# A change to a kernel

A Trainium2 kernel in raw Bass. Each change is traced through the code before it is run; then its result is given, and at the end why.

## The inputs

From the reference program:

~~~python
D_MODEL = 1024
BATCH = 1
SEQ = 256
DEPTH = 2
N_MIXERS = 2
N_GLA_LAYERS = (DEPTH + 1) // 2
N_SB_LAYERS = DEPTH // 2
D_FF = 2816
EPS = 1e-6
GLA_HEADS = 4
GLA_DK = D_MODEL // 2
GLA_DV = D_MODEL
GLA_HK = GLA_DK // GLA_HEADS
GLA_HV = GLA_DV // GLA_HEADS
GLA_GATE_RANK = 16
GLA_GATE_TAU = 16.0
GLA_CHUNK = 64
GLA_IN_COLS = GLA_DK + GLA_DK + GLA_DV + GLA_DV + GLA_GATE_RANK
SB_HEADS = 16
SB_HD = D_MODEL // SB_HEADS
SB_QBLOCK = 128
SB_IN_COLS = 3 * D_MODEL
DEPTH_2 = 1
N_META = 16
NORM_EPS = 1e-6
SSM_WIDTH = D_MODEL // 2
SSM_GROUP = 16
SSM_GROUPS = SSM_WIDTH // SSM_GROUP
SSM_STATE = 64
ML_WIDTH = D_MODEL
ML_HEADS = 4
ML_HEAD_DIM = ML_WIDTH // ML_HEADS
ML_CHUNK = 64
ML_CONV = 4
ML_QKV_BLOCK = 4
PEER_HEADS = 8
PEER_NKEYS = 128
PEER_EXPERTS = PEER_NKEYS * PEER_NKEYS
PEER_TOPK = 16
PEER_QDIM = 256
PEER_HALF = PEER_QDIM // 2
PEER_TOKEN_BLOCK = 256
IN_COLS = SSM_WIDTH + 2 * ML_WIDTH + 2 * D_MODEL
_drawn_inputs = setup_inputs
def setup_inputs(seed=0):
    out = dict(first_inputs(seed))
    for name, value in second_inputs(seed + 1).items():
        if name != "x":
            out[name + "_2"] = value
    return out
def setup_inputs(seed=0):
    import zlib
    import numpy as np
    out = dict(_drawn_inputs(seed))
    spreads = {}
    factors = {'ffn2_norm': 3.636,
     'gla_o_norm': 3.187,
     'ssm_a_re_2': 64.0,
     'ssm_a_im_2': 40.656,
     'ssm_log_dt_2': 42.64,
     'ssm_b_re_2': 51.456,
     'ssm_b_im_2': 51.44,
     'ssm_c_re_2': 53.32,
     'ssm_c_im_2': 53.64,
     'ssm_w_glu_2': 10.582,
     'ssm_b_glu_2': 178.587,
     'ml_conv_b_2': 3.092,
     'ml_norm_g_2': 4.697,
     'norm2_g_2': 5.113,
     'final_norm_g_2': 21.953,
     'ml_skip_2': 3.249}
    for name, (base, spread) in spreads.items():
        noise = np.random.default_rng([zlib.crc32(name.encode()), seed]).standard_normal(out[name].shape)
        drawn = base * np.exp(spread * noise) if base else spread * noise
        out[name] = __import__('jax').numpy.asarray(drawn.astype(out[name].dtype))
    for name, factor in factors.items():
        out[name] = (out[name] * factor).astype(out[name].dtype)
    return out
~~~

## The kernel

This version passes the check below. Parts that the changes do not touch are left out, as marked.

~~~python
from contextlib import ExitStack
import numpy as np
import concourse.bass as bass
from concourse import mybir
F32 = mybir.dt.float32
BF16 = mybir.dt.bfloat16
F32R = mybir.dt.float32r
U32 = mybir.dt.uint32
ACT = mybir.ActivationFunctionType
ALU = mybir.AluOpType
AX_X = mybir.AxisListType.X
P = 128
D = 1024
DC = D // P
SEQ = 256
META = 16
TOK = SEQ + META
DFF = 2816
FT = DFF // P
GLA_H, GLA_K, GLA_V, GLA_RANK, GLA_C = 4, 128, 256, 16, 64
GLA_B = SEQ // GLA_C
# ... lines 22 to 27 stand in the diff
PE_SLOTS = 8
EPS = 1e-6
EXP_AND_LN = "natural_log_exp_and_others"
TWO_PI = 2 * np.pi
ROUND = 12582912.0
RAW = 6
SPLIT = 4
# ... lines 35 to 46 left out
AT, PACKETS = packet_plan()
SMALL = {}
# ... lines 49 to 56 left out
    SMALL[_name] = (_n, _width)
# ... lines 58 to 61 left out
class Counted:
    def __init__(self, sem):
        self.sem, self.n = sem, 0
    def __call__(self, ins):
        self.n += 1
        return ins.then_inc(self.sem, 1)
    def settle(self, eng):
        eng.wait_ge(self.sem, self.n)
# ... lines 70 to 84 left out
def spread(ap, n):
    return ap.unsqueeze(2).to_broadcast([ap.shape[0], ap.shape[1], n])
def bcast(ap, n):
    return ap.unsqueeze(1).to_broadcast([ap.shape[0], n, ap.shape[1]])
def raw_slot(k, n):
    return k.raw[:, n % RAW, :]
def parts_of(k, n):
    return k.split[:, n % SPLIT, 0, :], k.split[:, n % SPLIT, 1, :]
# ... lines 93 to 98 left out
def mm_packet(k, pe, n, out, t0=0, T=SEQ, kc=DC, col=0, width=128):
# ... lines 100 to 104 left out
def refill(k, act, n, i=None):
    m = n + SPLIT
    if i is None:
        if m >= PACKETS:
            return
        act.wait_ge(k.tile_done, n + 1)
        act.wait_ge(k.landed[m % RAW], 16 * (m // RAW + 1))
    else:
        act.wait_ge(k.tile_done, i * BODY + (n + 1))
        act.wait_ge(k.landed[m % RAW], i * (16 * BODY // RAW) + 16 * (m // RAW + 1))
    act.activation(parts_of(k, m)[0], raw_slot(k, m), ACT.Copy).then_inc(k.hi_done, 1)
def split(k, dve, c, src, t0=0, T=SEQ):
    k.dve(dve.tensor_copy(k.xs[:, 0, c, t0:t0 + T], src))
    k.dve.settle(dve)
    return dve.tensor_tensor(k.xs[:, 1, c, t0:t0 + T], src, k.xs[:, 0, c, t0:t0 + T].bitcast(F32), ALU.subtract)
def stage_end(k, eng, who):
    k.stage[who] += 1
    eng.drain().then_inc(k.stage_sem[who], 1)
# ... lines 123 to 132 stand in the diff
        return
    act.wait_ge(k.ss_ready, r + 1)
    act.activation(k.rms[:, 0:T], k.ps[:, 7, 0:T], ACT.Sqrt, bias=k.eps, scale=1.0 / D).then_inc(k.rms_ready, 1)
def norm_pe(k, pe, r, T=SEQ):
    for c in range(DC):
        if c % 4 == 0:
            pe.wait_ge(k.sq_ready, 2 * r + c // 4 + 1)
        last = pe.matmul(k.ps[:, 7, 0:T], k.ones, k.sq[:, c, 0:T], start=(c == 0), stop=(c == DC - 1))
    last.then_inc(k.ss_ready, 1)
def norm_low(k, dve, q, x, gain, T=SEQ, t0=0):
    for c in range(DC):
        g = k.small["gains"][:, gain * DC + c:gain * DC + c + 1]
        dve.wait_ge(k.xh_ready, DC * q + c + 1)
        dve.scalar_tensor_tensor(out=k.xs[:, 1, c, t0:t0 + T], in0=x[:, c, :], scalar=g,
                                 in1=k.xs[:, 0, c, t0:t0 + T].bitcast(F32), op0=ALU.mult, op1=ALU.subtract
                                 ).then_inc(k.xl_ready, 1)
def norm_rstd(k, dve, r, T=SEQ):
# ... lines 150 to 152 left out
def columns_pe(k, pe, q):
# ... lines 154 to 157 left out
    last.then_inc(k.col_ss, 1)
def columns_act(k, act, q):
    act.wait_ge(k.col_ss, q + 1)
    act.activation(k.rcol, k.ps[:, 5:7, 0], ACT.Sqrt, bias=k.eps, scale=1.0 / D).then_inc(k.col_rms, 1)
def columns_dve(k, dve, q, ready=None):
    dve.wait_ge(k.col_rms, q + 1)
# ... lines 164 to 166 left out
    else:
        dve.reciprocal(k.rcol, k.rcol).then_inc(ready, 1)
        dve.wait_ge(ready, 1)
class Tiles:
    def __init__(self, k, engs):
        self.k, self.engs, self.base = k, engs, (k.dve_tiles, k.act_tiles)
# ... lines 173 to 177 left out
    def wait_emptied(self, pe, n):
        if self.engs[n] == "D":
            pe.wait_ge(self.k.dve_emptied, self.base[0] + self.engs[:n + 1].count("D"))
        else:
            pe.wait_ge(self.k.act_emptied, self.base[1] + self.engs[:n + 1].count("A"))
# ... lines 183 to 194 stand in the diff
        k.dve(dve.memset(k.ones, 1.0))
        k.dve(dve.memset(k.one_col, 1.0))
        k.dve(dve.memset(k.neg_ones, -1.0))
        k.dve(dve.memset(k.zero_bf, 0.0))
        k.dve(dve.memset(k.ones_row, 1.0))
    @block.gpsimd
    def _(pool):
        k.pool(pool.memset(k.ident, 1.0))
        k.pool(pool.memset(k.keep_ge, 1.0))
        k.pool(pool.memset(k.keep_gt, 1.0))
        k.pool(pool.memset(k.neg_tri, -1.0))
        k.pool(pool.memset(k.head_row, 1.0))
        k.pool(pool.memset(k.block4, 1.0))
        k.pool(pool.iota(k.iota16, pattern=[[0, 16], [1, 16]], base=0, channel_multiplier=0,
                         allow_small_or_imprecise_dtypes=True))
        k.pool.settle(pool)
        k.pool(pool.affine_select(out=k.ident, in_=k.ident, compare_op=ALU.is_equal, fill=0.0, base=0,
                                  pattern=[[1, P]], channel_multiplier=-1))
        k.pool(pool.affine_select(out=k.keep_ge, in_=k.keep_ge, compare_op=ALU.is_ge, fill=0.0, base=0,
                                  pattern=[[1, P]], channel_multiplier=-1))
        k.pool(pool.affine_select(out=k.keep_gt, in_=k.keep_gt, compare_op=ALU.is_gt, fill=0.0, base=0,
                                  pattern=[[1, P]], channel_multiplier=-1))
        k.pool(pool.affine_select(out=k.neg_tri, in_=k.neg_tri, compare_op=ALU.is_ge, fill=0.0, base=0,
                                  pattern=[[-1, P]], channel_multiplier=1))
        k.pool(pool.affine_select(out=k.head_row, in_=k.head_row, compare_op=ALU.is_equal, fill=0.0, base=0,
                                  pattern=[[1, ML_H], [0, P]], channel_multiplier=-1))
        k.pool(pool.affine_select(out=k.block4, in_=k.block4, compare_op=ALU.is_ge, fill=0.0, base=0,
                                  pattern=[[-4, 32]], channel_multiplier=1))
        k.pool.settle(pool)
        k.pool(pool.affine_select(out=k.block4, in_=k.block4, compare_op=ALU.is_ge, fill=0.0, base=3,
                                  pattern=[[4, 32]], channel_multiplier=-1))
    @block.gpsimd
    def _(pool):
        pool.engine_nop().then_inc(k.consts_made, 1)
    for engine in (block.scalar, block.vector, block.tensor):
        engine(lambda e: e.wait_ge(k.consts_made, 1))
    all_end(k, block)
def all_end(k, block):
    block.scalar(lambda e: stage_end(k, e, "act"))
    block.vector(lambda e: stage_end(k, e, "dve"))
    block.tensor(lambda e: stage_end(k, e, "pe"))
# ... lines 236 to 243 stand in the diff
                sp.wait_ge(k.lo_done, (i - 1) * RAW + (s + 1))
                sp.dma_start(k.raw[:, s, :], wstream[bass.ds(i * RAW + s, 1)].rearrange("a p m -> p (a m)")
                             ).then_inc(k.landed[s], 16)
        for n in range(full * RAW, PACKETS):
            sp.wait_ge(k.lo_done, n - RAW + 1)
            sp.dma_start(k.raw[:, n % RAW, :], wstream[n]).then_inc(k.landed[n % RAW], 16)
def low_parts(k, block, first, last):
    @block.gpsimd
    def _(pool):
        def one(n, i=None):
            pool.wait_ge(k.hi_done, n + 1 if i is None else i * BODY + (n + 1))
            hi, lo = parts_of(k, n)
            pool.tensor_tensor(lo, raw_slot(k, n), hi.bitcast(F32), ALU.subtract).then_inc(k.lo_done, 1)
        turns = (last - first) // BODY
        if turns > 1:
            with pool.Fori(0, turns) as i:
                for j in range(BODY):
# ... lines 261 to 358 stand in the diff
    k.norms += 1
    k.early += 1
    gate_ps, up_ps = [k.ps[:, 4 + b, 0:SEQ] for b in range(2)], [k.ps[:, 6 + b, 0:SEQ] for b in range(2)]
    y = k.ps[:, 0:4, :]
# ... lines 363 to 369 stand in the diff
        refill(k, act, packet)
        one(0, base + 1)
        refill(k, act, packet + 1)
        refill(k, act, packet + 2)
        one(1, base + 2)
        refill(k, act, packet + 3)
        refill(k, act, packet + 4)
        with act.Fori(0, (FT - 2) // 4) as i:
            for j in range(4):
                n = packet + 5 + 3 * j
                refill(k, act, n, i)
                one(j % 2, i * 4 + (base + 3 + j))
                refill(k, act, n + 1, i)
                refill(k, act, n + 2, i)
        refill(k, act, packet + 3 * FT - 1)
    @block.vector
    def _(dve):
        norm_low(k, dve, e, x, gain)
        norm_rstd(k, dve, r)
        def one(b, f, n_gate, n_up, first=False):
            dve.wait_ge(k.tile_done, n_gate)
            if not first:
                dve.wait_ge(k.silu_ready, f - 2)
            dve.tensor_tensor(k.gate_t[:, b, :], gate_ps[b], k.rstd[:, 0:SEQ], ALU.mult).then_inc(k.gate_ready, 1)
            dve.wait_ge(k.tile_done, n_up)
            dve.wait_ge(k.silu_ready, f)
            h, hh, hl = k.gate_s[:, b, :], k.h[:, b, 0, :], k.h[:, b, 1, :]
            dve.tensor_tensor(h, h, up_ps[b], ALU.mult).then_inc(k.h_made, 1)
            dve.wait_ge(k.h_made, f)
            dve.tensor_copy(hh, h).then_inc(k.h_high, 1)
            dve.wait_ge(k.h_high, f)
            dve.tensor_tensor(hl, h, hh.bitcast(F32), ALU.subtract).then_inc(k.h_ready, 1)
        one(0, base + 1, packet + 1, packet + 2, first=True)
        one(1, base + 2, packet + 3, packet + 4, first=True)
        with dve.Fori(0, (FT - 2) // 4) as i:
            for j in range(4):
                n = packet + 5 + 3 * j
                one(j % 2, i * 4 + (base + 3 + j), i * BODY + (n + 1), i * BODY + (n + 2))
        dve.wait_ge(k.h_ready, base + FT)
# ... lines 409 to 421 stand in the diff
            pe.matmul(y[:, b, :], k.zero_bf[:, 0:P], k.zero_bf, start=True, stop=False, skip_group_check=True)
        def half(w, b, n, wait, first=False):
            pe.wait_ge(k.lo_done, wait)
            hi, lo = (p.rearrange("p (c m) -> p c m", c=DC) for p in parts_of(k, n))
            for c in range(DC):
                if first:
                    pe.wait_ge(k.xl_ready, DC * e + c + 1)
                last = matmul3(pe, (gate_ps, up_ps)[w][b], hi[:, c, :], lo[:, c, :],
                               k.xs[:, 0, c, 0:SEQ], k.xs[:, 1, c, 0:SEQ], c == 0, c == DC - 1)
            last.then_inc(k.tile_done, 1)
        def down(b, n, wait, f, stop=False):
            pe.wait_ge(k.h_ready, f)
            pe.wait_ge(k.lo_done, wait)
            hi, lo = parts_of(k, n)
            for c in range(DC):
                last = matmul3(pe, y[:, c // 2, (c % 2) * SEQ:(c % 2 + 1) * SEQ], hi[:, c * P:(c + 1) * P],
                               lo[:, c * P:(c + 1) * P], k.h[:, b, 0, :], k.h[:, b, 1, :], False, stop,
                               skip_group_check=True)
            last.then_inc(k.tile_done, 1)
        half(0, 0, packet, packet + 1, first=True)
        norm_pe(k, pe, r)
        half(1, 0, packet + 1, packet + 2)
        half(0, 1, packet + 2, packet + 3)
        pe.wait_ge(k.rms_ready, r + 1)
        half(1, 1, packet + 3, packet + 4)
        down(0, packet + 4, packet + 5, base + 1)
        with pe.Fori(0, (FT - 2) // 4) as i:
            for j in range(4):
                n = packet + 5 + 3 * j
                pe.wait_ge(k.h_ready, i * 4 + (base + 1 + j))
                half(0, j % 2, n, i * BODY + (n + 1))
                half(1, j % 2, n + 1, i * BODY + (n + 2))
# ... lines 454 to 460 stand in the diff
    def _(pe):
        for n in range(8):
            if n == 0:
                pe.wait_ge(ready, count)
            tiles.wait_free(pe, n)
            wait_packet(k, pe, packet + n)
            mm_packet(k, pe, packet + n, k.ps[:, n % 4, 0:SEQ]).then_inc(k.tile_done, 1)
    @block.scalar
    def _(act):
        for n in range(8):
            refill(k, act, packet + n)
    @block.vector
    def _(dve):
        for n in range(8):
# ... lines 475 to 481 stand in the diff
            free()
        wait_packet(k, pe, n0 + j)
        hi, lo = (p.rearrange("p (c m) -> p c m", c=2) for p in parts_of(k, n0 + j))
# ... lines 485 to 489 left out
        last.then_inc(k.tile_done, 1)
def gated_linear_attention(k, block, gain):
    x = k.x[:, :, META:TOK]
    sm, ps = k.small, k.ps
# ... lines 494 to 514 left out
    osq = k.arena.t[:, zb_at:zb_at + 2 * H * SEQ].rearrange("p (h t) -> p h t", h=H)
    rms = take(H, SEQ)
# ... lines 517 to 522 stand in the diff
        columns_act(k, act, cq)
        for n in range(3):
# ... lines 525 to 542 left out
        for n in range(8):
            refill(k, act, p0 + 16 + n)
            act.wait_ge(k.dve_emptied, tiles.base[0] + 13 + n)
# ... lines 546 to 554 left out
    def _(dve):
# ... lines 556 to 573 left out
        rstd = k.rstd[:, 0:SEQ]
        for n in range(4):
            dve.wait_ge(k.tile_done, p0 + n + 1)
# ... lines 577 to 638 left out
    def _(pe):
# ... lines 640 to 696 left out
        for h in range(H):
            pe.wait_ge(k.gla_sq, h + 1)
            if h == 0:
                for n in range(16, 20):
                    tiles.wait_emptied(pe, n)
# ... lines 702 to 708 left out
def stick_breaking(k, block, gain):
    x = k.x[:, :, META:TOK]
    ps = k.ps
# ... lines 712 to 720 left out
    tiles = Tiles(k, ["D"] * 20)
    p0 = AT["sb_in"]
    N3 = 3 * P
    diag = lambda a: a.rearrange("p (j t) -> p j t", j=3)[:, 0:3:2, :]
# ... lines 725 to 734 stand in the diff
                b = ps[:, 4 + h % 2, 0:N3]
                a = ab[:, h % 2, :]
                act.wait_ge(k.sb_z, h + 1)
                if h >= 2:
                    act.wait_ge(k.sb_sp, h - 1)
                k.act(act.activation(a, b, ACT.Abs))
                k.act.settle(act)
                k.act(act.activation(a, a, ACT.Exp, scale=-1.0))
                k.act.settle(act)
                act.activation(a, a, ACT.Ln, bias=k.one_col).then_inc(k.sb_ln, 1)
            if h >= 1:
                g = h - 1
                act.wait_ge(k.sb_log, g + 1)
                if g >= 2:
                    act.wait_ge(k.sb_av, g - 1)
# ... lines 750 to 755 stand in the diff
        rstd = k.rstd[:, 0:SEQ]
        for n in range(16):
            dve.wait_ge(k.tile_done, p0 + n + 1)
            if n < 8:
                i = dve.scalar_tensor_tensor(out=qs[:, n, :], in0=ps[:, n % 4, 0:SEQ], scalar=SB_D ** -0.5, in1=rstd,
                                             op0=ALU.mult, op1=ALU.mult)
# ... lines 762 to 772 stand in the diff
                if h >= 2:
                    dve.wait_ge(k.sb_log, h - 1)
                s = spl[:, h % 2, :]
                k.dve(dve.scalar_tensor_tensor(out=s, in0=ps[:, 4 + h % 2, 0:N3], scalar=0.0, in1=ab[:, h % 2, :],
                                               op0=ALU.max, op1=ALU.add))
# ... lines 778 to 785 left out
            if h >= 2 and (h - 2) % 2 == 1:
                g = h - 2
                dve.wait_ge(k.sb_av, g + 1)
                split(k, dve, g // 2, ps[:, 6 + (g // 2) % 2, 0:SEQ]).then_inc(k.mix_ready, 1)
    @block.tensor
    def _(pe):
        pe.wait_ge(k.xl_ready, DC * (e0 + 1))
        for n in range(16):
            tiles.wait_free(pe, n)
            wait_packet(k, pe, p0 + n)
            mm_packet(k, pe, p0 + n, ps[:, n % 4, 0:SEQ]).then_inc(k.tile_done, 1)
# ... lines 797 to 799 left out
        for half in range(2):
            def free():
                for t in range(2):
                    tiles.wait_free(pe, 16 + 2 * half + t)
            wide_packets(k, pe, p0 + 16 + 4 * half, (2 * half, 2 * half + 1), free)
        tiles.wait_emptied(pe, 19)
        pe.wait_ge(k.col_rms, cq + 1)
        for h in range(SB_H + 2):
# ... lines 808 to 824 left out
            if h >= 2:
                g = h - 2
                pe.wait_ge(k.sb_w, g + 1)
                if g >= 4 and g % 2 == 0:
                    pe.wait_ge(k.mix_ready, k.mixes + g // 2 - 1)
# ... lines 830 to 832 left out
                pe.matmul(b[:, 0:SEQ], v(0), w[:, g % 2, 0:SEQ], start=True, stop=False, skip_group_check=True)
                pe.matmul(b[:, P:SEQ], v(1), w[:, g % 2, SEQ:N3], start=False, stop=True, skip_group_check=True
                          ).then_inc(k.sb_av, 1)
    k.mixes += DC
# ... lines 837 to 842 stand in the diff
    block.scalar(lambda act: norm_act(k, act, r, x, None))
    block.tensor(lambda pe: norm_pe(k, pe, r))
    @block.vector
    def _(dve):
        norm_rstd(k, dve, r)
        for c in range(DC):
            g = k.small["gains"][:, gain * DC + c:gain * DC + c + 1]
            dve.scalar_tensor_tensor(out=x[:, c, :], in0=x[:, c, :], scalar=g, in1=k.rstd[:, 0:SEQ],
                                     op0=ALU.mult, op1=ALU.mult)
    all_end(k, block)
def input_and_states(k, block, gain):
    ps, sm = k.ps, k.small
# ... lines 855 to 862 left out
    bim = sm["b_im"].rearrange("p (j m) -> p j m", j=4)
    cre = sm["c_re"].rearrange("p (c m) -> p c m", c=S5_C)
    cim = sm["c_im"].rearrange("p (c m) -> p c m", c=S5_C)
    ec, es = k.s5_ec, k.s5_es
    p0, pg, po = AT["w_in"], AT["s5_glu"], AT["s5_out"]
    tiles = Tiles(k, ["D"] * 36)
    bank = (0, 1, 2, 7)
# ... lines 870 to 876 stand in the diff
            if n >= 13:
                act.wait_ge(k.dve_emptied, tiles.base[0] + n)
                s = k.sig[:, n - 13, :]
                act.activation(s, s, ACT.Sigmoid)
        act.wait_ge(k.dve_emptied, tiles.base[0] + 36)
        s = k.sig[:, 23, :]
        act.activation(s, s, ACT.Sigmoid).then_inc(k.sig_made, 1)
        for j in range(4):
            act.wait_ge(k.s5_y, j + 1)
            act.activation(y[:, j, :], y[:, j, :], ACT.Gelu_apprx_tanh).then_inc(k.s5_gelu, 1)
        act.preload_act_table(ACT.Sigmoid)
        for j in range(4):
            act.wait_ge(k.tile_done, pg + j // 2 + 1)
            if j % 2 == 0:
                refill(k, act, pg + j // 2)
            act.activation(yg[:, j, :], ps[:, j, 0:SEQ], ACT.Sigmoid, bias=sm["b_glu"][:, j:j + 1]
                           ).then_inc(k.s5_sig, 1)
        for n in range(4):
            refill(k, act, po + n)
# ... lines 896 to 902 stand in the diff
        def empty(n):
            dve.wait_ge(k.tile_done, p0 + n + 1)
            b = ps[:, bank[n % 4], :]
            if n < 12:
                dst = k.u[:, n, :] if n < 4 else k.xm[:, n - 4, 3:3 + TOK]
                dve.tensor_tensor(dst, b[:, 0:TOK], k.rstd, ALU.mult).then_inc(k.dve_emptied, 1)
            else:
                dve.tensor_tensor(k.sig[:, n - 12, :], b[:, 0:SEQ], k.rstd[:, META:TOK], ALU.mult
                                  ).then_inc(k.dve_emptied, 1)
        for n in range(4):
            empty(n)
        for c in range(S5_C):
            b = c % 2
            br, bi = ps[:, 3, 0:TOK], ps[:, 4, 0:TOK]
            dve.wait_ge(k.s5_bu, c + 1)
            if c:
                dve.wait_ge(k.s5_h, c)
# ... lines 920 to 922 left out
            dve.tensor_tensor(t4[:, 3, :], br, es[:, c, :], ALU.mult).then_inc(k.s5_bu_used, 1)
            k.dve.settle(dve)
            dve.wait_ge(k.s5_bu_used, c + 1)
# ... lines 926 to 939 left out
            if c >= 2:
                dve.wait_ge(k.s5_cu, c - 1)
            k.dve(dve.tensor_tensor(hh[:, b, 0, :], t4[:, 0, :], t4[:, 1, :], ALU.subtract))
            k.dve.settle(dve)
            dve.scalar_tensor_tensor(out=hh[:, b, 1, :], in0=t4[:, 2, :], scalar=-1.0, in1=t4[:, 3, :],
                                     op0=ALU.mult, op1=ALU.subtract).then_inc(k.s5_h, 1)
            if c % 4 == 3:
                j = c // 4
                dve.wait_ge(k.s5_cu, c + 1)
                dve.scalar_tensor_tensor(out=y[:, j, :], in0=k.u[:, j, META:TOK], scalar=sm["s5_d"][:, j:j + 1],
                                         in1=y_ps[j], op0=ALU.mult, op1=ALU.add).then_inc(k.s5_y, 1)
        dve.wait_ge(k.s5_h, S5_C)
        convolve(k, dve, 0)
        for j in range(4):
            dve.wait_ge(k.s5_gelu, j + 1)
            split(k, dve, j, y[:, j, :]).then_inc(k.s5_ys, 1)
# ... lines 956 to 971 left out
    def _(pe):
        def tile(n):
# ... lines 974 to 977 left out
            t0, T = (0, TOK) if n < 12 else (META, SEQ)
# ... lines 979 to 1044 left out
def mlstm(k, block):
    ps, sm = k.ps, k.small
# ... lines 1047 to 1070 left out
    def _(act):
# ... lines 1072 to 1104 left out
    def _(dve):
        for m, name in enumerate(("wq", "wk", "wv")):
            for c in range(DC):
                w4 = sm[name][:, 4 * c:4 * c + 4]
                last = dve.tensor_tensor(bd[:, m, c, :].rearrange("p (n j) -> p n j", j=4), bcast(w4, 32),
# ... lines 1110 to 1185 left out
    def _(pe):
        for n in range(3 * DC):
# ... lines 1188 to 1196 left out
            src = xc[:, c, :] if m < 2 else k.xm[:, c, 3:3 + TOK]
# ... lines 1198 to 1269 left out
def mix_out(k, block):
    tiles = Tiles(k, ["D"] * 8)
    packet = AT["ml_out"]
    ps = k.ps
    @block.tensor
    def _(pe):
        for n in range(8):
            tiles.wait_free(pe, n)
            wait_packet(k, pe, packet + n)
            mm_packet(k, pe, packet + n, ps[:, n % 4, 0:SEQ]).then_inc(k.tile_done, 1)
    @block.scalar
    def _(act):
        for n in range(8):
            refill(k, act, packet + n)
    @block.vector
    def _(dve):
        for n in range(8):
            dve.wait_ge(k.tile_done, packet + n + 1)
            g, s = k.sig[:, 16 + n, :], k.sig[:, 8 + n, :]
            dve.tensor_tensor(g, g, ps[:, n % 4, 0:SEQ], ALU.mult).then_inc(k.dve_emptied, 1)
        dve.wait_ge(k.dve_emptied, tiles.base[0] + 8)
        k.dve(dve.tensor_tensor(k.sig[:, 8:16, :], k.sig[:, 8:16, :], k.sig[:, 16:24, :], ALU.add))
        k.dve.settle(dve)
        for c in range(DC):
            split(k, dve, c, k.sig[:, 8 + c, :]).then_inc(k.mix_ready, 1)
    k.mixes += DC
    add_projection(k, block, AT["w_out"], k.mix_ready, k.mixes)
def peer(k, block, gain, ins, out):
    ps, sm = k.ps, k.small
# ... lines 1299 to 1307 left out
    k.sq = take(DC, TOK)
# ... lines 1309 to 1329 left out
    tiles = Tiles(k, ["A"] * 16)
    hp = lambda a: a.rearrange("p h k -> p (h k)")
    @block.scalar
    def _(act):
# ... lines 1334 to 1382 left out
    def _(pe):
# ... lines 1384 to 1422 left out
    def _(pool):
        for ph in range(4):
            tab = (ins["u_tab"], ins["v_tab"])[ph % 2]
            with pool.Fori(0, turns // 2) as i:
                for half in range(2):
                    pool.wait_ge(k.px_ids, i * 2 + (turns * ph + half + 1))
                    for s in range(NS):
                        pool.wait_ge(k.px_free, i * (2 * NS) + (NS * (turns * ph + half) + s + 1))
                        pool.sem_inc(k.px_go, 1)
                        pool.indirect_dma_start(rows[:, s, :], None, tab,
                                                bass.IndirectOffsetOnAxis(ap=ids[:, half, s:s + 1], axis=0)
                                                ).then_inc(k.px_in[s], 16)
    @block.vector
    def _(dve):
# ... lines 1437 to 1455 left out
        def choose(t):
# ... lines 1457 to 1472 left out
            for i in range(2):
                for lo in (0, HK // 2):
                    yield lambda i=i, lo=lo: k.dve(dve.tensor_tensor(
# ... lines 1476 to 1479 left out
                for lo in (0, HK // 2):
                    yield lambda i=i, lo=lo: k.dve(dve.tensor_reduce(
# ... lines 1482 to 1484 left out
            for ph in (2 * t, 2 * t + 1):
                yield lambda ph=ph: k.dve(dve.tensor_copy(expert[:, ph * HK:(ph + 1) * HK], sel[:, 0, :]))
# ... lines 1487 to 1502 left out
        for step in choose(0):
# ... lines 1504 to 1523 left out
        def turn(ph, i, half, beside=None, done=0, plain=()):
            t, for_v = ph // 2, ph % 2
            used = lambda n: i * (2 * NS) + (NS * (turns * ph + half + 1) + n)
            steps = beside(i * 2 + half) if beside else ()
# ... lines 1528 to 1532 left out
            for s in range(NS):
# ... lines 1534 to 1543 left out
                if steps:
                    dve.wait_ge(k.px_route, i * (2 * NS) + (done + NS * half + s + 1))
                    dve.sem_inc(k.px_step, 1)
                    steps[s]().then_inc(k.px_route, 1)
# ... lines 1548 to 1562 left out
        def residual(t):
            dve.tensor_tensor(acc[:, t, :], acc[:, t, :], xt[:, t, :], ALU.add).then_inc(k.px_acc, 1)
# ... lines 1565 to 1570 left out
        phase(0, 0, n, beside=sub_key)
# ... lines 1572 to 1574 left out
        steps = list(choose(1))
# ... lines 1576 to 1590 left out
        finish(1)
class Shared:
# ... lines 1593 to 1621 stand in the diff
def build_program(nc, ins, out, upto=99, probe=None):
    with ExitStack() as ctx:
# ... lines 1624 to 1628 left out
        k.split = ctx.enter_context(nc.sbuf_tensor("split", [P, SPLIT, 2, D], F32R))
        k.xs = ctx.enter_context(nc.sbuf_tensor("xs", [P, 2, DC, TOK], F32R))
        k.h = ctx.enter_context(nc.sbuf_tensor("h", [P, 2, 2, SEQ], F32R))
        k.ps = ctx.enter_context(nc.psum_tensor("ps", [P, 8, 512], F32))
        k.zero_bf = ctx.enter_context(nc.sbuf_tensor("zero_bf", [P, 512], BF16))[:, :]
        k.w_gk2 = ctx.enter_context(nc.sbuf_tensor("w_gk2_sb", [GLA_RANK, GLA_H * P], F32))
        k.b_if = ctx.enter_context(nc.sbuf_tensor("b_if_sb", [2 * ML_H, 1], F32))
        k.landed = [ctx.enter_context(nc.semaphore(f"landed{s}")) for s in range(RAW)]
        k.px_in = [ctx.enter_context(nc.semaphore(f"px_in{s}")) for s in range(PE_SLOTS)]
        k.stage_sem = {e: ctx.enter_context(nc.semaphore(f"stage_{e}")) for e in ("pe", "act", "dve")}
        k.stage = {e: 0 for e in k.stage_sem}
# ... lines 1640 to 1645 stand in the diff
        k.small_all = take(SMALL_W)
        k.small = {n: k.small_all[:, a:a + w] for n, (a, w) in SMALL.items()}
        k.rms, k.rstd, k.rcol = take(TOK), take(TOK), take(2)
# ... lines 1649 to 1653 left out
        k.ones_row = take(TOK)
# ... lines 1655 to 1663 stand in the diff
        ]
        low = k.arena.at
        k.sq = take(DC, TOK)
        k.gate_t, k.gate_s = take(2, SEQ), take(2, SEQ)
        shared = k.arena.at
# ... lines 1669 to 1676 stand in the diff
        if upto >= 3:
            feed_forward(k, block, 1, GAIN["ffn2_0"], AT["ffn1"])
        k.arena.at = shared
        k.s5_ec, k.s5_es = take(S5_C, TOK), take(S5_C, TOK)
        tables = k.arena.at
        k.s5_big = [take(S5_C, P) for _ in range(2)]
# ... lines 1683 to 1690 stand in the diff
        top = width - 4 * TOK - DC * (TOK + 3) - 24 * SEQ
# ... lines 1692 to 1706 left out
        if upto >= 9:
            k.arena.at = low
            peer(k, block, GAIN["norm2"], ins, out)
        else:
            probe(k, block)
def lay_out(a):
    a = {n: np.asarray(v) for n, v in a.items()}
    def columns(w, width=P):
# ... lines 1715 to 1740 left out
    gains = np.concatenate([feat(v) for v in (
# ... lines 1742 to 1756 left out
    small = {
# ... lines 1758 to 1770 left out
    for n, (_, w) in SMALL.items():
# ... lines 1772 to 1781 left out
def kernel(**inputs):
# ... lines 1783 to 1786 left out
    ins = {n: nc.dram_tensor(n, v.shape, mybir.dt.from_np(v.dtype), kind="ExternalInput").ap()
# ... lines 1788 to 1792 left out
~~~

## The check

Each version is built for the chip and then run in the instruction-level simulator with its race detector on. The run must end, and the outputs must be finite and agree with the reference within bounds. A version can fail by a data race, a semaphore race, a deadlock, NaN or inf, wrong values, a read of memory that it has not written, or a refusal by the build. The simulator fills memory that was never written with NaN and refuses most reads of bytes that still belong to an earlier tile.

## Change 1, to the kernel above

~~~diff
--- before.py
+++ after.py
@@ -22,6 +22,9 @@
 SB_H, SB_D = 16, 64
 S5_C = 16
 S5_W = 512
+S5_BESIDE = 2200
+S5_STEP = 190
+S5_ANGLES = 10
 ML_H, ML_D = 4, 256
 PE_H, PE_K, PE_N = 8, 16, 128
 HK = PE_H * PE_K
@@ -123,10 +126,14 @@
     for other, sem in k.stage_sem.items():
         if other != who:
             eng.wait_ge(sem, k.stage[who])
-def norm_act(k, act, r, x, gain, T=SEQ, t0=0):
+def norm_act(k, act, r, x, gain, T=SEQ, t0=0, between=lambda: None):
+    made, k.x_made = k.x_made, [None] * DC
     for c in range(DC if gain is not None else 0):
+        if made[c]:
+            act.wait_ge(*made[c])
         g = k.small["gains"][:, gain * DC + c:gain * DC + c + 1]
         act.activation(k.xs[:, 0, c, t0:t0 + T], x[:, c, :], ACT.Copy, scale=g).then_inc(k.xh_ready, 1)
+    between()
     for h in range(2):
         act.activation(k.sq[:, 4 * h:4 * h + 4, 0:T], x[:, 4 * h:4 * h + 4, :], ACT.Square).then_inc(k.sq_ready, 1)
     if r is None:
@@ -183,12 +190,7 @@
 def setup(k, block):
     @block.scalar
     def _(act):
-        for dst, src in k.small_loads:
-            act.dma_start(dst, src).then_inc(k.small_in, 16)
-        act.wait_ge(k.small_in, 16 * len(k.small_loads))
-        for n in range(SPLIT):
-            act.wait_ge(k.landed[n], 16)
-            act.activation(parts_of(k, n)[0], raw_slot(k, n), ACT.Copy).then_inc(k.hi_done, 1)
+        act.wait_ge(k.x_in, 32)
     @block.vector
     def _(dve):
         k.dve(dve.memset(k.eps, EPS))
@@ -236,8 +238,12 @@
 def weights_in(k, block, wstream):
     @block.sync
     def _(sp):
+        for dst, src in k.first_loads:
+            sp.dma_start(dst, src).then_inc(k.x_in, 16)
         for n in range(RAW):
             sp.dma_start(k.raw[:, n, :], wstream[n]).then_inc(k.landed[n], 16)
+        for dst, src in k.small_loads:
+            sp.dma_start(dst, src).then_inc(k.small_in, 16)
         full = PACKETS // RAW
         with sp.Fori(1, full) as i:
             for s in range(RAW):
@@ -261,98 +267,88 @@
                     one(first + j, i)
         for n in range(first + BODY * turns if turns > 1 else first, last):
             one(n)
-def s5_parameters(k, block):
+def s5_functions(k, act, part):
     sm = k.small
-    t = k.s5_tmp
-    @block.scalar
-    def _(act):
+    if part == 0:
         act.activation(k.s5_dt, sm["log_dt"], ACT.Exp).then_inc(k.s5_act, 1)
+    else:
         act.wait_ge(k.s5_er, 1)
         act.activation(k.s5_r, k.s5_ere, ACT.Exp).then_inc(k.s5_act, 1)
         act.wait_ge(k.s5_th, 1)
         act.activation(k.s5_sin, k.s5_theta, ACT.Sin).then_inc(k.s5_act, 1)
         act.activation(k.s5_half, k.s5_theta, ACT.Sin, scale=0.5).then_inc(k.s5_act, 1)
-    @block.vector
-    def _(dve):
-        def tt(out, a, b, op):
-            k.dve(dve.tensor_tensor(out, a, b, op))
-            k.dve.settle(dve)
-        def ts(out, a, s1, s2, op0, op1):
-            k.dve(dve.tensor_scalar(out, a, s1, s2, op0, op1))
-            k.dve.settle(dve)
+def s5_steps(k, dve):
+    sm = k.small
+    t = k.s5_tmp
+    n16 = S5_C
+    def tt(out, a, b, op, n=n16):
+        return n, lambda: k.dve(dve.tensor_tensor(out, a, b, op))
+    def ts(out, a, s1, s2, op0, op1):
+        return n16, lambda: k.dve(dve.tensor_scalar(out, a, s1, s2, op0, op1))
+    def first():
         dve.wait_ge(k.s5_act, 1)
         dve.tensor_tensor(k.s5_ere, sm["a_re"], k.s5_dt, ALU.mult).then_inc(k.s5_er, 1)
-        tt(k.s5_theta, sm["a_im"], k.s5_dt, ALU.mult)
-        ts(t[0], k.s5_theta, 1.0 / TWO_PI, ROUND, ALU.mult, ALU.add)
-        ts(t[0], t[0], -ROUND, -6.28125, ALU.add, ALU.mult)
-        tt(k.s5_theta, k.s5_theta, t[0], ALU.add)
-        c2 = round((TWO_PI - 6.28125) * 2 ** 23) / 2 ** 23
-        for part in (c2, TWO_PI - 6.28125 - c2):
-            ts(t[1], t[0], part / 6.28125, None, ALU.mult, ALU.bypass)
-            tt(k.s5_theta, k.s5_theta, t[1], ALU.add)
-        dve.tensor_scalar(k.s5_theta, k.s5_theta, 3.1415925, -3.1415925, ALU.min, ALU.max).then_inc(k.s5_th, 1)
+    def sines():
         dve.wait_ge(k.s5_act, 4)
-        tt(t[0], k.s5_half, k.s5_half, ALU.mult)
-        ts(k.s5_cos, t[0], -2.0, 1.0, ALU.mult, ALU.add)
-        tt(t[0], k.s5_r, k.s5_cos, ALU.mult)
-        ts(t[0], t[0], -1.0, None, ALU.add, ALU.bypass)
-        tt(t[1], k.s5_r, k.s5_sin, ALU.mult)
-        tt(t[2], sm["a_re"], sm["a_re"], ALU.mult)
-        tt(t[3], sm["a_im"], sm["a_im"], ALU.mult)
-        tt(t[4], t[2], t[3], ALU.add)
-        k.dve(dve.reciprocal(t[5], t[4]))
-        k.dve.settle(dve)
-        tt(t[2], t[0], sm["a_re"], ALU.mult)
-        tt(t[3], t[1], sm["a_im"], ALU.mult)
-        tt(t[2], t[2], t[3], ALU.add)
-        tt(k.s5_cre, t[2], t[5], ALU.mult)
-        tt(t[2], t[1], sm["a_re"], ALU.mult)
-        tt(t[3], t[0], sm["a_im"], ALU.mult)
-        tt(t[2], t[2], t[3], ALU.subtract)
-        dve.tensor_tensor(k.s5_cim, t[2], t[5], ALU.mult).then_inc(k.s5_coef, 1)
-def s5_tables(k, block):
-    sm = k.small
-    @block.gpsimd
-    def _(pool):
-        t = k.s5_tmp
-        def tt(out, a, b, op):
-            k.pool(pool.tensor_tensor(out, a, b, op))
-            k.pool.settle(pool)
-        pool.wait_ge(k.s5_coef, 1)
-        cre = sm["c_re"].rearrange("p (c m) -> p c m", c=S5_C)
-        cim = sm["c_im"].rearrange("p (c m) -> p c m", c=S5_C)
-        ar, ai = spread(k.s5_cre, 32), spread(k.s5_cim, 32)
-        w = [k.s5_big[i // 2][:, :, 32 * (i % 2):32 * (i % 2) + 32] for i in range(4)]
-        tt(w[0], cre, ar, ALU.mult)
-        tt(w[1], cim, ai, ALU.mult)
-        tt(w[2], cre, ai, ALU.mult)
-        tt(w[3], cim, ar, ALU.mult)
-        tt(cre, w[0], w[1], ALU.subtract)
-        tt(cim, w[2], w[3], ALU.add)
-        ec, es = k.s5_ec, k.s5_es
-        k.pool(pool.memset(ec[:, :, 0:1], 1.0))
-        k.pool(pool.memset(es[:, :, 0:1], 0.0))
-        k.pool.settle(pool)
-        pc, pn = k.s5_cos, k.s5_sin
-        n = 1
-        while n < TOK:
-            m = min(n, TOK - n)
-            bc, bs = spread(pc, m), spread(pn, m)
-            a, b = k.s5_big[0][:, :, 0:m], k.s5_big[1][:, :, 0:m]
-            tt(a, ec[:, :, 0:m], bc, ALU.mult)
-            tt(b, es[:, :, 0:m], bs, ALU.mult)
-            tt(ec[:, :, n:n + m], a, b, ALU.subtract)
-            tt(a, ec[:, :, 0:m], bs, ALU.mult)
-            tt(b, es[:, :, 0:m], bc, ALU.mult)
-            tt(es[:, :, n:n + m], a, b, ALU.add)
-            tt(t[0], pc, pc, ALU.mult)
-            tt(t[1], pn, pn, ALU.mult)
-            tt(t[2], pc, pn, ALU.mult)
-            tt(pc, t[0], t[1], ALU.subtract)
-            k.pool(pool.tensor_tensor(pn, t[2], t[2], ALU.add))
-            k.pool.settle(pool)
-            n *= 2
-        pool.engine_nop().then_inc(k.s5_made, 1)
+        k.dve(dve.tensor_tensor(t[0], k.s5_half, k.s5_half, ALU.mult))
+    yield n16, first
+    yield tt(k.s5_theta, sm["a_im"], k.s5_dt, ALU.mult)
+    yield ts(t[0], k.s5_theta, 1.0 / TWO_PI, ROUND, ALU.mult, ALU.add)
+    yield ts(t[0], t[0], -ROUND, -6.28125, ALU.add, ALU.mult)
+    yield tt(k.s5_theta, k.s5_theta, t[0], ALU.add)
+    c2 = round((TWO_PI - 6.28125) * 2 ** 23) / 2 ** 23
+    for part in (c2, TWO_PI - 6.28125 - c2):
+        yield ts(t[1], t[0], part / 6.28125, None, ALU.mult, ALU.bypass)
+        yield tt(k.s5_theta, k.s5_theta, t[1], ALU.add)
+    yield n16, lambda: dve.tensor_scalar(k.s5_theta, k.s5_theta, 3.1415925, -3.1415925, ALU.min, ALU.max
+                                         ).then_inc(k.s5_th, 1)
+    yield n16, sines
+    yield ts(k.s5_cos, t[0], -2.0, 1.0, ALU.mult, ALU.add)
+    yield tt(t[0], k.s5_r, k.s5_cos, ALU.mult)
+    yield ts(t[0], t[0], -1.0, None, ALU.add, ALU.bypass)
+    yield tt(t[1], k.s5_r, k.s5_sin, ALU.mult)
+    yield tt(t[2], sm["a_re"], sm["a_re"], ALU.mult)
+    yield tt(t[3], sm["a_im"], sm["a_im"], ALU.mult)
+    yield tt(t[4], t[2], t[3], ALU.add)
+    yield n16, lambda: k.dve(dve.reciprocal(t[5], t[4]))
+    yield tt(t[2], t[0], sm["a_re"], ALU.mult)
+    yield tt(t[3], t[1], sm["a_im"], ALU.mult)
+    yield tt(t[2], t[2], t[3], ALU.add)
+    yield tt(k.s5_cre, t[2], t[5], ALU.mult)
+    yield tt(t[2], t[1], sm["a_re"], ALU.mult)
+    yield tt(t[3], t[0], sm["a_im"], ALU.mult)
+    yield tt(t[2], t[2], t[3], ALU.subtract)
+    yield tt(k.s5_cim, t[2], t[5], ALU.mult)
+    cre = sm["c_re"].rearrange("p (c m) -> p c m", c=S5_C)
+    cim = sm["c_im"].rearrange("p (c m) -> p c m", c=S5_C)
+    ar, ai = spread(k.s5_cre, 32), spread(k.s5_cim, 32)
+    w = [k.s5_big[i // 2][:, :, 32 * (i % 2):32 * (i % 2) + 32] for i in range(4)]
+    m = S5_C * 32
+    yield tt(w[0], cre, ar, ALU.mult, m)
+    yield tt(w[1], cim, ai, ALU.mult, m)
+    yield tt(w[2], cre, ai, ALU.mult, m)
+    yield tt(w[3], cim, ar, ALU.mult, m)
+    yield tt(cre, w[0], w[1], ALU.subtract, m)
+    yield tt(cim, w[2], w[3], ALU.add, m)
+    ec, es = k.s5_ec, k.s5_es
+    yield n16, lambda: k.dve(dve.memset(ec[:, :, 0:1], 1.0))
+    yield n16, lambda: k.dve(dve.memset(es[:, :, 0:1], 0.0))
+    pc, pn = k.s5_cos, k.s5_sin
+    n = 1
+    while n < TOK:
+        m = min(n, TOK - n)
+        bc, bs = spread(pc, m), spread(pn, m)
+        a, b = k.s5_big[0][:, :, 0:m], k.s5_big[1][:, :, 0:m]
+        for x, y, z, op in ((bc, bs, ec, ALU.subtract), (bs, bc, es, ALU.add)):
+            yield tt(a, ec[:, :, 0:m], x, ALU.mult, S5_C * m)
+            yield tt(b, es[:, :, 0:m], y, ALU.mult, S5_C * m)
+            yield tt(z[:, :, n:n + m], a, b, op, S5_C * m)
+        yield tt(t[0], pc, pc, ALU.mult)
+        yield tt(t[1], pn, pn, ALU.mult)
+        yield tt(t[2], pc, pn, ALU.mult)
+        yield tt(pc, t[0], t[1], ALU.subtract)
+        yield tt(pn, t[2], t[2], ALU.add)
+        n *= 2
 def feed_forward(k, block, q, gain, packet):
     x = k.x[:, :, META:TOK]
     r, e = k.norms, k.early
@@ -363,7 +359,12 @@
     base = FT * q
     @block.scalar
     def _(act):
-        norm_act(k, act, r, x, gain)
+        def first_parts():
+            if packet == 0:
+                for n in range(SPLIT):
+                    act.wait_ge(k.landed[n], 16)
+                    act.activation(parts_of(k, n)[0], raw_slot(k, n), ACT.Copy).then_inc(k.hi_done, 1)
+        norm_act(k, act, r, x, gain, between=first_parts)
         def one(b, f):
             act.wait_ge(k.gate_ready, f)
             act.activation(k.gate_s[:, b, :], k.gate_t[:, b, :], ACT.Silu).then_inc(k.silu_ready, 1)
@@ -409,13 +410,15 @@
         k.dve(dve.tensor_scalar(k.rstd[:, 0:SEQ], k.rstd[:, 0:SEQ], 0.5, None, ALU.mult))
         k.dve.settle(dve)
         dve.wait_ge(k.tile_done, packet + 3 * FT)
-        for b in range(4):
-            k.dve(dve.tensor_tensor(k.sq[:, 2 * b:2 * b + 2, 0:SEQ], y[:, b, :].rearrange("p (a t) -> p a t", a=2),
-                                    bcast(k.rstd[:, 0:SEQ], 2), ALU.mult))
-        k.dve.settle(dve)
-        for b in range(4):
-            xb = x[:, 2 * b:2 * b + 2, :]
-            dve.tensor_tensor(xb, xb, k.sq[:, 2 * b:2 * b + 2, 0:SEQ], ALU.add)
+        for b in range(5):
+            if b:
+                k.dve.settle(dve)
+            if b < 4:
+                k.dve(dve.tensor_tensor(k.sq[:, 2 * b:2 * b + 2, 0:SEQ], y[:, b, :].rearrange("p (a t) -> p a t", a=2),
+                                        bcast(k.rstd[:, 0:SEQ], 2), ALU.mult))
+            if b:
+                xb = x[:, 2 * b - 2:2 * b, :]
+                dve.tensor_tensor(xb, xb, k.sq[:, 2 * b - 2:2 * b, 0:SEQ], ALU.add).then_inc(k.x_added, 1)
     @block.tensor
     def _(pe):
         for b in range(4):
@@ -454,7 +457,7 @@
                 down((1 + j) % 2, n + 2, i * BODY + (n + 3), i * 4 + (base + 2 + j))
         n = packet + 3 * FT - 1
         down((FT - 1) % 2, n, n + 1, base + FT, stop=True)
-    all_end(k, block)
+    k.x_made = [(k.x_added, 4 * q + c // 2 + 1) for c in range(DC)]
 def add_projection(k, block, packet, ready, count):
     tiles = Tiles(k, ["D"] * 8)
     @block.tensor
@@ -475,7 +478,7 @@
             dve.wait_ge(k.tile_done, packet + n + 1)
             xb = k.x[:, n, META:TOK]
             dve.tensor_tensor(xb, k.ps[:, n % 4, 0:SEQ], xb, ALU.add).then_inc(k.dve_emptied, 1)
-    all_end(k, block)
+    k.x_made = [(k.tile_done, packet + 8)] * (DC - 1) + [(k.dve_emptied, tiles.base[0] + 8)]
 def wide_packets(k, pe, n0, banks, free):
     for j in range(4):
         if j == 0:
@@ -517,6 +520,8 @@
     wlr = sm["w_lr"].rearrange("p (c m) -> p c m", c=DC)
     tiles = Tiles(k, ["D"] * 20)
     p0 = AT["gla_in"]
+    for engine in (block.scalar, block.vector, block.tensor):
+        engine(lambda e: e.wait_ge(k.small_in, 16 * len(k.small_loads)))
     @block.scalar
     def _(act):
         norm_act(k, act, r, x, gain)
@@ -725,10 +730,13 @@
     mask = bcast(k.keep_gt, 2)
     @block.scalar
     def _(act):
+        s5_functions(k, act, 0)
         norm_act(k, act, r, x, gain)
         columns_act(k, act, cq)
         for n in range(24):
             refill(k, act, p0 + n)
+            if n == 1:
+                s5_functions(k, act, 1)
         act.preload_act_table_set(EXP_AND_LN)
         for h in range(SB_H + 1):
             if h < SB_H:
@@ -750,6 +758,15 @@
                 act.activation(w[:, g % 2, :], ps[:, 4 + g % 2, 0:N3], ACT.Exp).then_inc(k.sb_exp, 1)
     @block.vector
     def _(dve):
+        steps = list(s5_steps(k, dve))
+        def beside(most):
+            elements = 0
+            while steps and elements < most:
+                cost, step = steps.pop(0)
+                step()
+                k.dve.settle(dve)
+                elements += cost + S5_STEP
+        beside(S5_ANGLES * (S5_C + S5_STEP))
         norm_low(k, dve, e0, x, gain)
         norm_rstd(k, dve, r)
         columns_dve(k, dve, cq)
@@ -762,11 +779,14 @@
             else:
                 i = dve.tensor_tensor(ks[:, n - 8, :], ps[:, n % 4, 0:SEQ], rstd, ALU.mult)
             i.then_inc(k.dve_emptied, 1)
+            beside(S5_BESIDE)
         for half in range(2):
             dve.wait_ge(k.tile_done, p0 + 16 + 4 * (half + 1))
             for t in range(2):
                 dve.tensor_scalar(vt[:, t, half * 512:(half + 1) * 512], ps[:, 2 * half + t, :], k.rcol[:, t:t + 1],
                                   None, ALU.mult).then_inc(k.dve_emptied, 1)
+            beside(3 * S5_BESIDE)
+        beside(10 ** 9)
         for h in range(SB_H + 2):
             if h < SB_H:
                 dve.wait_ge(k.sb_ln, h + 1)
@@ -837,6 +857,7 @@
     add_projection(k, block, AT["sb_out"], k.mix_ready, k.mixes)
     k.arena.at = mark
 def final_of_first(k, block, gain):
+    all_end(k, block)
     x = k.x[:, :, META:TOK]
     r = k.norms
     k.norms += 1
@@ -870,7 +891,6 @@
     y_ps = [ps[:, 5 + j // 2, (j % 2) * SEQ:(j % 2 + 1) * SEQ] for j in range(4)]
     @block.scalar
     def _(act):
-        act.wait_ge(k.s5_made, 1)
         norm_act(k, act, r, k.x, gain, TOK)
         for n in range(36):
             refill(k, act, p0 + n)
@@ -896,7 +916,6 @@
         silu_conv(k, act)
     @block.vector
     def _(dve):
-        dve.wait_ge(k.s5_made, 1)
         k.dve(dve.memset(k.xm[:, :, 0:3], 0.0))
         norm_low(k, dve, e0, k.x, gain, TOK)
         norm_rstd(k, dve, r, TOK)
@@ -1593,29 +1612,29 @@
     pass
 def name_semaphores(k, sem):
     (k.lo_done, k.tile_done, k.hi_done, k.xh_ready, k.sq_ready, k.ss_ready, k.rms_ready,
-     k.xl_ready, k.col_ss, k.col_rms, k.dve_emptied, k.act_emptied, k.small_in, k.consts_made,
-     k.gate_ready, k.silu_ready, k.h_made, k.h_high, k.h_ready, k.mix_ready, k.sig_made,
-     k.rows_in, k.keys_in, k.stored) = (
+     k.xl_ready, k.col_ss, k.col_rms, k.dve_emptied, k.act_emptied, k.x_in, k.consts_made,
+     k.small_in, k.gate_ready, k.silu_ready, k.h_made, k.h_high, k.h_ready, k.x_added,
+     k.mix_ready, k.sig_made, k.rows_in, k.keys_in, k.stored) = (
         sem(n) for n in """lo_done tile_done hi_done xh_ready sq_ready ss_ready rms_ready xl_ready col_ss
-        col_rms dve_emptied act_emptied small_in consts_made gate_ready silu_ready
-        h_made h_high h_ready mix_ready sig_made rows_in keys_in stored""".split())
+        col_rms dve_emptied act_emptied x_in consts_made small_in gate_ready
+        silu_ready h_made h_high h_ready x_added mix_ready sig_made rows_in keys_in
+        stored""".split())
     (k.gla_dve, k.gla_act, k.gla_s, k.gla_silu, k.gla_o, k.gla_sq, k.gla_ss, k.gla_rms,
      k.gla_wlr, k.gla_pe, k.gla_lr, k.gla_qk, k.gla_st, k.gla_copied) = (
         sem(n) for n in """gla_dve gla_act gla_s gla_silu gla_o gla_sq gla_ss gla_rms gla_wlr gla_pe gla_lr
         gla_qk gla_st gla_copied""".split())
     (k.sb_z, k.sb_sp, k.sb_ln, k.sb_log, k.sb_av, k.sb_exp, k.sb_w) = (
         sem(n) for n in """sb_z sb_sp sb_ln sb_log sb_av sb_exp sb_w""".split())
-    (k.s5_act, k.s5_er, k.s5_th, k.s5_h, k.s5_coef, k.s5_made, k.s5_y, k.s5_gelu, k.s5_sig,
-     k.s5_bu, k.s5_bu_used, k.s5_cu, k.s5_ys, k.s5_yg) = (
-        sem(n) for n in """s5_act s5_er s5_th s5_h s5_coef s5_made s5_y s5_gelu s5_sig s5_bu s5_bu_used s5_cu
-        s5_ys s5_yg""".split())
+    (k.s5_act, k.s5_er, k.s5_th, k.s5_h, k.s5_y, k.s5_gelu, k.s5_sig, k.s5_bu, k.s5_bu_used,
+     k.s5_cu, k.s5_ys, k.s5_yg) = (
+        sem(n) for n in """s5_act s5_er s5_th s5_h s5_y s5_gelu s5_sig s5_bu s5_bu_used s5_cu s5_ys s5_yg""".split())
     (k.ml_conv, k.ml_xc, k.ml_qkv, k.ml_gate, k.ml_act, k.ml_gf, k.ml_dve, k.ml_mb, k.ml_den,
      k.ml_exp, k.ml_hz, k.ml_ss, k.ml_s, k.ml_sq, k.ml_rms, k.ml_bd, k.ml_vcopied, k.ml_vt,
      k.ml_vtc, k.ml_cc, k.ml_num, k.ml_sT) = (
         sem(n) for n in """ml_conv ml_xc ml_qkv ml_gate ml_act ml_gf ml_dve ml_mb ml_den ml_exp ml_hz ml_ss
         ml_s ml_sq ml_rms ml_bd ml_vcopied ml_vt ml_vtc ml_cc ml_num ml_sT""".split())
-    (k.pr_s, k.pr_sc, k.pr_rcol, k.pr_t, k.pr_tc, k.pr_gl, k.pr_g, k.pr_ga, k.pr_e) = (
-        sem(n) for n in """pr_s pr_sc pr_rcol pr_t pr_tc pr_gl pr_g pr_ga pr_e""".split())
+    (k.pr_s, k.pr_sc, k.pr_rcol, k.pr_t, k.pr_tc, k.pr_g, k.pr_gl, k.pr_ga, k.pr_e) = (
+        sem(n) for n in """pr_s pr_sc pr_rcol pr_t pr_tc pr_g pr_gl pr_ga pr_e""".split())
     (k.px_dots, k.px_gelu, k.px_acc, k.px_rms, k.px_out, k.px_ids, k.px_free, k.px_go,
      k.px_route, k.px_w, k.px_step) = (
         sem(n) for n in """px_dots px_gelu px_acc px_rms px_out px_ids px_free px_go px_route px_w px_step""".split())
@@ -1640,6 +1659,7 @@
         k.dve = Counted(ctx.enter_context(nc.semaphore("dve_steps")))
         k.act = Counted(ctx.enter_context(nc.semaphore("act_steps")))
         k.pool = Counted(ctx.enter_context(nc.semaphore("pool_steps")))
+        k.x_made = [None] * DC
         k.norms = k.early = k.columns = k.mixes = k.dve_tiles = k.act_tiles = 0
         take = k.arena.take
         k.x = take(DC, TOK)
@@ -1655,9 +1675,10 @@
         k.s5_r, k.s5_sin, k.s5_cos, k.s5_cre, k.s5_cim = (take(S5_C) for _ in range(5))
         k.s5_dt, k.s5_ere, k.s5_theta, k.s5_half = (take(S5_C) for _ in range(4))
         k.s5_tmp = [take(S5_C) for _ in range(6)]
+        g = SMALL["gains"][1]
+        k.first_loads = [(k.x[:, :, META:TOK], ins["xT"]), (k.small_all[:, 0:g], ins["small"][:, 0:g])]
         k.small_loads = [
-            (k.x[:, :, META:TOK], ins["xT"]),
-            (k.small_all, ins["small"]),
+            (k.small_all[:, g:], ins["small"][:, g:]),
             (k.x[:, :, 0:META], ins["metaT"]),
             (k.w_gk2[:, :], ins["w_gk2"]),
             (k.b_if[:, :], ins["b_if"]),
@@ -1669,8 +1690,7 @@
         block = ctx.enter_context(nc.Block())
         weights_in(k, block, ins["wstream"])
         setup(k, block)
-        s5_parameters(k, block)
-        low_parts(k, block, 0, min(AT["sb_out"] + SPLIT, PACKETS))
+        low_parts(k, block, 0, PACKETS)
         feed_forward(k, block, 0, GAIN["ffn1_0"], AT["ffn0"])
         if upto >= 2:
             gated_linear_attention(k, block, GAIN["mix_0"])
@@ -1683,8 +1703,6 @@
         if upto >= 4:
             feed_forward(k, block, 2, GAIN["ffn1_1"], AT["ffn2"])
             stick_breaking(k, block, GAIN["mix_1"])
-            s5_tables(k, block)
-            low_parts(k, block, AT["sb_out"] + SPLIT, PACKETS)
         if upto >= 5:
             feed_forward(k, block, 3, GAIN["ffn2_1"], AT["ffn3"])
             final_of_first(k, block, GAIN["final"])
~~~

### Trace

1. The diff, hunk by hunk.
 - Constants `S5_BESIDE`, `S5_STEP`, `S5_ANGLES`.
 - `norm_act`: waits on `k.x_made[c]` before each chunk; a `between` hook precedes the squares.
 - `setup`: ACT waits `x_in` 32; loads and first high parts move out.
 - `weights_in`: SP now issues `first_loads`, the six packets, then `small_loads`.
 - `s5_parameters`/`s5_tables`: replaced by `s5_functions` on ACT and the generator `s5_steps` on DVE; Pool no longer builds tables.
 - `feed_forward` ACT: first high parts for packet 0.
 - `feed_forward` DVE tail: multiply and add are pipelined over `b`, with `x_added` increments.
 - `feed_forward` end: `all_end` replaced by an `x_made` list on `x_added`.
 - `add_projection` end: `all_end` replaced by an `x_made` list on `tile_done` and `dve_emptied`.
 - GLA: wait on `small_in`. `stick_breaking`: S5 work interleaved. `final_of_first`: opens with `all_end`.
 - `input_and_states`: `s5_made` waits dropped. Semaphores renamed, loads split, Pool given one `low_parts` range.

2. Loads. `first_loads` has two DMAs, each incrementing `x_in` by 16, and ACT waits for 32, the full count of both. DVE and PE use `x` and `gains` only behind ACT's `xh_ready`/`sq_ready`. `small_in` reaches `16 * len(k.small_loads)` and ACT, DVE and PE wait for exactly that before GLA. Whether `gains` sits at column 0 of `small` is decided in left-out lines; it stays open.

3. First high parts. For packet 0 ACT does 8 copies, then 4 high parts, then the squares. PE in ffn0 runs `half(0, 0, ...)`, waiting for `lo_done` 1, before `norm_pe`. Pool needs `hi_done` 1, which ACT supplies without any PE input, so there is no cycle.

4. S5 steps. Could DVE's wait for `s5_act` 4 deadlock? The first `beside` has budget 10 × 206 = 2060, and each step costs 206, so exactly ten steps run: `first`, theta, two `ts`, one `tt`, two pairs, the clamp. Step 11, `sines`, runs after tile 0 is emptied. ACT reaches `s5_functions(k, act, 1)` after `refill` of p0 and p0+1, which needs `tile_done` p0+2. PE fills tile 1 in bank 1, which needs no emptying of that stage's tile 0. ACT then passes `s5_er` 1 and `s5_th` 1, both given in the first ten steps, so `s5_act` gets to 4. The wait is met.

5. Generator closures. `tt` and `ts` bind their operands as arguments, so the loop names `x`, `y`, `z`, `m` are taken per step. Each step is followed by `k.dve.settle(dve)`, so the chained reads are ordered. `first` and the clamp increment other semaphores, but their results `s5_ere` and the clamped theta are read by ACT behind `s5_er` and `s5_th`. Tables are finished by `beside(10 ** 9)`, and their later readers in `input_and_states` are behind the `all_end` calls of `final_of_first`. That accounts for the dropped `s5_made`.

6. `feed_forward` tail. At b=0 the product for chunks 0 and 1 goes into `k.sq`; at b=1 settle, product 1, then add 0 with `x_added`; b=4 settles and adds the last pair. Four increments per call, and chunk c waits for `4 * q + c // 2 + 1`: for q=0 that is 1,1,2,2,3,3,4,4. The ACT squares into `k.sq` come after the wait for 4, so all DVE reads of `k.sq` precede them. This side is ordered.

7. What else did `all_end` order? It made PE wait for DVE's drain before a new stage. In `feed_forward`, PE's first instructions are
 `for b in range(4):`
 `pe.matmul(y[:, b, :], k.zero_bf[:, 0:P], k.zero_bf, start=True, ...)`
 with no wait in front; the diff context runs straight into that matmul. `y` is banks 0 to 3.

8. Case ffn1 to ffn2, called one after the other with only arena lines between. PE's last act in ffn1 is `down((FT - 1) % 2, n, n + 1, base + FT, stop=True)`, which increments `tile_done` to `packet + 3 * FT`. DVE waits for that value, then reads `y[:, b, :]` for b=0..3 into `k.sq`. PE meanwhile goes directly to the four zeroing matmuls of ffn2 on the same banks 0..3. Does anything hold PE? Its next waits, `lo_done` in `half` and then `xl_ready`, come after the zeroing. So PE's write and DVE's read of the same bank, all partitions, have no order. The Trainium skill's PSUM page says such an access by two engines is not arbitrated and must be guarded by semaphore per bank and quadrant.

9. Case `add_projection` to `feed_forward`, in `stick_breaking` followed by ffn3. Tiles 0..7 use bank `n % 4`; PE finishes tile 7 in bank 3 and DVE must then read bank 3 after `tile_done` `packet + 8`. PE goes on to zero banks 0..3 with no wait on `dve_emptied`. Same unordered pair.

10. The other list: `[(k.tile_done, packet + 8)] * (DC - 1)`. Chunk n of `x` is written by DVE, signalled by `dve_emptied`, not by `tile_done`. `tile_done` at `packet + 8` shows PE finished tile 7. Even if `wait_free` (left out) holds tile 7 until bank 3's tile 3 is emptied, DVE's adds into chunks 4, 5 and 6 need not be done. ACT starts with c=0 and reads `x[:, c, :]` of chunks 4, 5, 6 before it meets the `dve_emptied` wait at c=7. Those SBUF reads are unordered with DVE's writes.

11. ffn0 to GLA: GLA's projection start on PE lies in left-out lines; the finding does not need it. `final_of_first` restores the barrier for its own stage, so the squares there, which skip the `made` waits when `gain` is None, are covered.

12. Ranking. The unordered accesses of steps 8 to 10 hold on every schedule, since no semaphore links them. If GLA ends in `add_projection`, as its following ffn1 suggests, the step 9 and 10 pairs come first; otherwise the ffn1 to ffn2 pair does. Zeroed sums would also yield wrong values, but the race detector should report the conflicting accesses earlier. No build refusal or deadlock emerged. The forecast is a data race.

Verdict before the run: it fails with a data race (chance of passing: 3 in 100).

### Result

The version failed with a data race.

~~~text
PsumBankConflict: PSUM bank conflict (core 0): PE WRITE(ps) and the earlier DVE READ(ps) both use PSUM bank 0, partitions 0-31, and nothing orders them: the earlier instruction is DVE instruction #245 and engine PE is only synchronized with DVE instructions through #244.
Prior Instruction I-2328 : DVE TensorTensor wait:S[tile_done]>=95 out=[dt.float32@arena_set+1104:[[32700, 128], [1, 256]]] in=[dt.float32@ps_set:[[4096, 128], [1, 256]], dt.float32@arena_set+1104:[[32700, 128], [1, 256]]] op=AluOpType.add  update:S[dve_emptied]++1
Current Instruction I-2610 :  PE Matmult out=[dt.float32@ps_set:[[4096, 128], [1, 512]]] in=[dt.bfloat16@zero_bf_set:[[512, 128], [1, 512]], dt.bfloat16@zero_bf_set:[[512, 128], [1, 128]]] start_tensor_calc=True stop_tensor_calc=False tile_size=(128, 128) tile_position=(0, 0) 
~~~

## Trying a fix

Step 9, at the GLA-to-ffn1 boundary step 12 foresaw: DVE #245 is `add_projection` tile 4 (x offset 1104 = 4·272+16), PE I-2610 the bank 0 zeroing. PE needs the final signal captured early. Step 10's list is mended; `peer` likely needs its lost barrier.

~~~diff
--- before.py
+++ after.py
@@ -358,4 +358,5 @@
     y = k.ps[:, 0:4, :]
     base = FT * q
+    emptied = k.x_made[-1]
     @block.scalar
     def _(act):
@@ -422,4 +423,6 @@
     @block.tensor
     def _(pe):
+        if emptied:
+            pe.wait_ge(*emptied)
         for b in range(4):
             pe.matmul(y[:, b, :], k.zero_bf[:, 0:P], k.zero_bf, start=True, stop=False, skip_group_check=True)
@@ -479,5 +482,5 @@
             xb = k.x[:, n, META:TOK]
             dve.tensor_tensor(xb, k.ps[:, n % 4, 0:SEQ], xb, ALU.add).then_inc(k.dve_emptied, 1)
-    k.x_made = [(k.tile_done, packet + 8)] * (DC - 1) + [(k.dve_emptied, tiles.base[0] + 8)]
+    k.x_made = [(k.dve_emptied, tiles.base[0] + 8)] * DC
 def wide_packets(k, pe, n0, banks, free):
     for j in range(4):
@@ -1314,4 +1317,5 @@
     k.mixes += DC
     add_projection(k, block, AT["w_out"], k.mix_ready, k.mixes)
+    all_end(k, block)
 def peer(k, block, gain, ins, out):
     ps, sm = k.ps, k.small
~~~

The last `dve_emptied` or `x_added` count follows every DVE read of banks 0 to 3, so the zeroing is ordered, and ACT now reads only finished chunks. DVE reaches those counts without the next stage, so no cycle appears. `emptied` is taken before `norm_act` clears the list. The open risks are hidden lines: the start of PE in GLA, the S5 work in its new place, and the entry of `peer`, where the barrier is back. A pass is likelier than not. Chance of passing: 77 in 100.

The patched version passed the check.

The pass confirms the captured wait, the new list and the barrier before `peer` together; no hunk ran alone, and nothing ran on a chip. The patch cures the fault but adds more order than needed. ACT gives up its overlap with the last adds, since all eight chunks now wait for the last. The `all_end` before `peer` takes back that part of the change; "`peer` likely needs its lost barrier" was a guess at left-out lines, and no run showed a need. No further printed place on the checked path needs mending.

## Why change 1 failed

The deciding rule is in the message and the Trainium skill's PSUM page: two engines on one bank and quadrant need a semaphore between them. In the passing kernel `all_end` gave it, as PE waited for DVE's drain before each next stage. The page says the hardware neither arbitrates nor stalls, so a chip would be harmed whenever the two overlap; a zeroing that lands first also loses the sum.

The trace in hindsight. Steps 7 and 9 decided it: the unguarded zeroing after `add_projection`. The reported pair is tile 4 in bank 0, while step 9 named tile 7 in bank 3 as its example; both are the same missing order. Step 12's condition, that GLA ends in `add_projection`, rested on left-out lines, and `tile_done` 95 supports it. Step 8's pair, ffn1 to ffn2, was not reached in the failing run; in the patched version the captured `x_added` count orders it. Step 10's second fault was not reported by a run, and is absent from the patched version, where each chunk waits on `dve_emptied` `tiles.base[0] + 8`. Step 2's open doubt over the column of `gains` is settled only as far as a simulator pass goes.

To carry over. When a stage-end barrier is replaced by waits on the data passed on, look at each engine's first instructions in the next stage: a write to a PSUM bank must be ordered after another engine's accesses to the same bank and quadrant in the previous stage, and a wait in front of it serves only if it follows those accesses.
